# A change to a kernel

A Trainium2 kernel in raw Bass. Each change is traced through the code before it is run; then its result is given, and at the end why.

## The inputs

From the reference program:

~~~python
D_MODEL = 1024
BATCH = 1
SEQ = 256
DEPTH = 2
N_MEM = 256
MIX_HALF = D_MODEL // 2
A_HEADS = 4
A_HEAD_DIM = MIX_HALF // A_HEADS
DILATED_GROUPS = ((128, 1), (512, 4), (2048, 16))
PAD_MULTIPLE = 2048
RG_WIDTH = MIX_HALF
RG_BLOCKS = 4
RG_BLOCK_DIM = RG_WIDTH // RG_BLOCKS
RG_C = 8.0
CONV_WIDTH = 4
POOL_WINDOWS = (2, 4, 8, 16)
POOL_GROUP_DIM = D_MODEL // len(POOL_WINDOWS)
XA_HEADS = 4
XA_HEAD_DIM = D_MODEL // XA_HEADS
D_FF = 4 * D_MODEL
IN_COLS = 3 * MIX_HALF + 2 * RG_WIDTH
N_EVEN = (DEPTH + 1) // 2
N_ODD = DEPTH // 2
EPS = 1e-6
MEM_LEN = 256
HEAD_DIM = 64
N_CONV_GROUPS = 6
CONV_CH = N_CONV_GROUPS * HEAD_DIM
CONV_WIDTH_2 = 31
N_Q_HEADS = 6
N_KV_HEADS = 2
SWA_Q = N_Q_HEADS * HEAD_DIM
SWA_KV = N_KV_HEADS * HEAD_DIM
WINDOW = 128
BLOCK = 128
N_MEM_HEADS = 4
MEM_W = N_MEM_HEADS * HEAD_DIM
D_MIX = CONV_CH + SWA_Q + MEM_W
D_IN = 2 * CONV_CH + SWA_Q + 2 * SWA_KV + MEM_W
D_FF_2 = 2816
ROPE_THETA = 10000.0
_drawn_inputs = setup_inputs
def setup_inputs(seed=0):
    out = dict(first_inputs(seed))
    for name, value in second_inputs(seed + 1).items():
        if name != "x":
            out[name + "_2"] = value
    return out
def setup_inputs(seed=0):
    import zlib
    import numpy as np
    out = dict(_drawn_inputs(seed))
    spreads = {}
    factors = {'mem_norm_g': 8.0,
     'mix_norm_g': 4.711,
     'xattn_norm_g': 8.0,
     'ev_q_norm_g': 8.0,
     'ev_k_norm_g': 8.0,
     'ev_gate_a_b': 8.0,
     'ev_gate_x_b': 8.0,
     'xa_q_norm_g': 8.0,
     'xa_k_norm_g': 8.0,
     'ffn1_norm_2': 5.941,
     'mix_norm_2': 5.474,
     'conv_b_2': 3.491,
     'conv_ln_g_2': 18.051,
     'conv_ln_b_2': 21.975,
     'swa_q_norm_2': 8.0,
     'swa_k_norm_2': 8.0,
     'swa_sinks_2': 32.4,
     'mem_norm_2': 8.0,
     'mem_q_norm_2': 8.0,
     'mem_k_norm_2': 8.0,
     'ffn2_norm_2': 6.538}
    for name, (base, spread) in spreads.items():
        noise = np.random.default_rng([zlib.crc32(name.encode()), seed]).standard_normal(out[name].shape)
        drawn = base * np.exp(spread * noise) if base else spread * noise
        out[name] = __import__('jax').numpy.asarray(drawn.astype(out[name].dtype))
    for name, factor in factors.items():
        out[name] = (out[name] * factor).astype(out[name].dtype)
    return out
~~~

## The kernel

This version passes the check below. Parts that the changes do not touch are left out, as marked.

~~~python
from contextlib import ExitStack
import itertools
import concourse.bass as bass
from concourse import mybir
import numpy as np
F32, F32R, BF16, I32 = mybir.dt.float32, mybir.dt.float32r, mybir.dt.bfloat16, mybir.dt.int32
ACT, ALU, AX = mybir.ActivationFunctionType, mybir.AluOpType, mybir.AxisListType
P = 128
S, D = 256, 1024
NT, KC = S // P, D // P
EPS = 1e-6
UNIT = 2048
SLOTS, LOW_SLOTS = 4, 6
# ... lines 14 to 19 left out
    at, out = 0, {}
# ... lines 21 to 32 left out
CONST, N_CONST = _columns([("ident", P), ("ones", P), ("freq", 32)])
MS, RX, MM, RM, EM, EMM = (slice(a, a + 2) for a in (0, 2, 4, 6, 8, 10))
MSJ, RJ = slice(12, 14), slice(14, 16)
HEADS = 16
SOFT = 48
POSF = slice(80, 82)
WH = 10
W_NM, W_DEN, W_SINK, W_NSINK, W_VAR = 96, 116, 136, 148, slice(154, 156)
VECTOR_STEPS = frozenset(("conv_tap", "decay", "lam_step", "trig_step", "den", "rden", "rowmax", "hsum", "hgain", "rot_sin",
                          "rot_cos", "tap", "oscaled", "inverse", "em", "qgain", "pad", "ypad",
                          "scan_in", "scan", "fold", "joined_gain", "gelu", "qk_gain", "mq_gain", "xnew", "caffine"))
class Marks:
    def __init__(self, nc, ctx, known):
        self.nc, self.ctx, self.known = nc, ctx, known
        self.sems, self.counts, self.values = {}, {}, {}
    def sem(self, name):
        if name not in self.sems:
            self.sems[name] = self.ctx.enter_context(self.nc.semaphore(name))
            self.counts[name] = 0
        return self.sems[name]
    def mark(self, name, *key, n=1):
        signal = "vector_step" if name in VECTOR_STEPS else name
        sem = self.sem(signal)
        self.counts[signal] += n
        assert (name, key) not in self.values, (name, key)
        self.values[name, key] = self.counts[signal]
        return sem, n
    def landed(self, name, *key):
        return self.mark(name, *key, n=16)
    def at(self, name, *key):
        signal = "vector_step" if name in VECTOR_STEPS else name
        return self.sem(signal), self.known[name, key] if self.known else 1
class Buffers:
    def __init__(self, nc, ctx):
        def sb(name, shape, dt=F32):
            return ctx.enter_context(nc.sbuf_tensor(name, shape, dt))
        self.w_hi = sb("w_hi", [P, SLOTS, UNIT], F32R)
        with nc.sbuf_tensor("raw", [P, LOW_SLOTS, UNIT], F32) as came:
            self.came = came
        self.w_lo = sb("w_lo", [P, LOW_SLOTS, UNIT], F32R)
        self.x = sb("x", [P, KC, S])
        self.xT = sb("xT", [P, KC, 2, S], F32R)
        self.memT = sb("memT", [P, KC, 2, S], F32R)
        with nc.sbuf_tensor("arena", [P, 16, 1024], F32) as arena:
# ... lines 77 to 86 stand in the diff
        self.trig = sb("trig", [P, 2, NT, 32])
        self.ident_b = sb("ident_b", [P, P], BF16)
        self.neg_b = sb("neg_b", [P, 2, 512], BF16)
        self.pos_i = sb("pos_i", [P, NT], I32)
        self.pairs = sb("pairs", [P, 3 * 286])
        self.ps = ctx.enter_context(nc.psum_tensor("ps", [P, 8, 512], F32))
    def raw(self, u, cs):
        return self.came[:, u % LOW_SLOTS, cs]
    def lo(self, u, cs):
        return self.w_lo[:, u % LOW_SLOTS, cs]
# ... lines 97 to 102 stand in the diff
    def gain(self, name):
        return self.sm[:, SMALL["g_" + name]]
    def lp(self, name):
        return self.par[:, LAYER[name]]
    def slot2(self, a):
        return self.arena[:, a:a + 2, :]
    def flat2(self, a):
        return self.arena[:, a:a + 2, :].rearrange("p a n -> p (a n)")
    def quad(self, a):
        return self.arena[:, a, :].rearrange("p (c n) -> p c n", c=4)
    def half(self, a, j):
        return self.arena[:, a, 512 * j:512 * j + 512]
    def pair(self, bank):
        return self.ps[:, bank, :].rearrange("p (k n) -> p k n", k=2)
    def hid(self, j):
        return self.tmp[:, j, :].rearrange("p (k n) -> p k n", k=2)
    def pb(self, tag):
        return self.arena[:, {"at": 0, "xa": 12, "sw": 7}[tag[:2]], :]
    def ptb(self, tag):
        return self.arena[:, {"at": 1, "xa": 13, "sw": 8}[tag[:2]], :]
    def taps_of(self, block, s, g):
        if block == 2:
            at = P * (2 * s + g)
            return self.tmp.rearrange("p a n -> p (a n)")[:, at:at + P]
        j = 2 * SHARED * block + 2 * (s - SHIFTS + SHARED) + g
        place, at = ((5, P * j) if j < 8 else (15, 512 + P * (j - 8)) if j < 12 else ((j - 12) // 2, 768 + P * (j % 2)))
        return self.arena[:, place, at:at + P]
    def by_head(self, col, heads):
        n = len(heads) if col == W_SINK else WH
        return self.stat[:, col:col + NT * n].rearrange("p (t h) -> p t h", t=NT)[:, :, heads.start:heads.stop]
    def xr(self):
        return self.flat2(0)[:, 0:4 * 259].rearrange("p (c n) -> p c n", c=4)
    def sq(self, c):
        return self.ff[:, 2 + c % 4, :]
    def sq_pair(self, b):
        return self.ff[:, 2 + 2 * (b % 2):4 + 2 * (b % 2), :]
    def acc(self):
        return self.ff[:, 6, :]
    def acc_m(self):
        return self.ff[:, 7, :]
    def factor(self):
        return self.ff[:, 8, :]
    def acc_j(self):
        return self.ff[:, 9, :]
# ... lines 147 to 202 left out
        at, n = t * P * self.tiles(pair, 0), P * self.tiles(pair, t)
# ... lines 204 to 212 left out
        at, dst = b.ps[:, 6:8, 0:390], b.arena[:, 9, 0:768]
    else:
        at, dst = b.ps[:, 2:4, 0:260], b.arena[:, 10, 512:1024]
# ... lines 216 to 226 left out
def shared_sums(b):
    return b.ff[:, 0:2, :]
def by_parity(ap):
    return ap.rearrange("p (n q) -> p q n", q=2)
def tensor_program(nc, b, M):
    pe, ps, at, mark = nc.tensor, b.ps, M.at, M.mark
    ident = b.c("ident")
    def tile(out, u, j, src, k, first, last):
        cs = slice(j * P, j * P + P)
        pe.matmul(out, b.hi(u, cs), src[:, k, 0, :], start=first, stop=False)
        pe.matmul(out, b.lo(u, cs), src[:, k, 0, :], start=False, stop=False)
        return pe.matmul(out, b.hi(u, cs), src[:, k, 1, :], start=False, stop=last)
    def high_part(bank, u, j, src, k, first):
        pe.matmul(ps[:, bank, :].rearrange("p (a n) -> p a n", a=2), b.hi(u, slice(j * P, j * P + P)), src[:, k, :, :],
                  start=first, stop=False)
    def low_part(bank, u, j, src, k, last):
        return pe.matmul(ps[:, bank, 0:S], b.lo(u, slice(j * P, j * P + P)), src[:, k, 0, :], start=False, stop=last)
    def up_unit(u, bank, of=None):
        pe.wait_ge(*at("hi", u))
        if of is None:
# ... lines 247 to 249 left out
            pe.wait_ge(*at("lo", u))
# ... lines 251 to 253 left out
        else:
            for k in range(KC):
# ... lines 256 to 258 left out
                if k == 0:
                    pe.wait_ge(*at("lo", u))
# ... lines 261 to 263 left out
    def head_unit(u, bank, of=None):
        pe.wait_ge(*at("lo", u))
# ... lines 266 to 272 left out
    def rows_part(u, out, t, src, ks, pitch, off, first, last_k):
        ts, n = slice(t * P, t * P + P), out.shape[-1]
        for j, k in enumerate(ks):
            cs = slice(off + j * pitch, off + j * pitch + n)
            h, l = src[:, k, 0, ts], src[:, k, 1, ts]
            pe.matmul(out, h, b.hi(u, cs), start=(first and j == 0), stop=False)
            pe.matmul(out, h, b.lo(u, cs), start=False, stop=False)
            last = pe.matmul(out, l, b.hi(u, cs), start=False, stop=(last_k and j == len(ks) - 1))
        return last
    def rows_units(u0, banks, src, halves, n, per_unit, between=None):
        for i, k in enumerate(range(0, KC, per_unit)):
# ... lines 284 to 286 left out
            pe.wait_ge(*at("lo", u))
# ... lines 288 to 293 left out
    def value_unit(u, bank):
        pe.wait_ge(*at("lo", u))
# ... lines 296 to 298 left out
    def out_projection(u0, f, order, wait_chunk, before=None, first_banks=range(4)):
        for i, ks in enumerate(order):
            u = u0 + i
            pe.wait_ge(*at("lo", u))
            if i < 3:
                for j, k in enumerate(ks):
                    wait_chunk(k)
                    for bk in first_banks if i + j == 0 else range(4):
                        out = b.pair(4 + bk)
                        if before:
                            before(k, bk)
                        for h in range(2):
                            last = tile(out[:, h, :], u, 8 * j + 2 * bk + h, b.xT, k, i + j + h == 0, False)
            else:
                for k in ks:
                    wait_chunk(k)
                for bk in range(4):
                    out = b.pair(4 + bk)
                    for h in range(2):
                        for j, k in enumerate(ks):
                            last = tile(out[:, h, :], u, 8 * j + 2 * bk + h, b.xT, k, False, j == 1 and h == 1)
                    if bk < 3:
                        last.then_inc(*mark("xo", f, bk))
            last.then_inc(*mark("unit", u))
    def column_sums(name, src, bank, at_col=0):
        for t in range(NT):
            last = pe.matmul(ps[:, bank, at_col + t:at_col + t + 1], src[:, t * P:t * P + P], b.c("ones")[:, 0:1],
                             start=True, stop=True)
        last.then_inc(*mark("csum", name))
    def stream_sums(f, bank):
        rest = chunks_left(f)
        pe.wait_ge(*(at("sqsum_x0") if f == "x0" else at("sqsum", f, KC - 1 - len(rest))))
        if rest:
            pe.wait_ge(*at("sq", f, KC - 1))
        srcs = [b.acc()] + [b.sq(c) for c in rest]
        for t in range(NT):
            for n, src in enumerate(srcs):
                last = pe.matmul(ps[:, bank, t:t + 1], src[:, t * P:t * P + P], b.c("ones")[:, 0:1], start=(n == 0),
                                 stop=(n == len(srcs) - 1))
        last.then_inc(*mark("csum", f))
    def memory_sums(tag, bank):
        pe.wait_ge(*at("sqsum_m", tag))
        column_sums(tag, b.acc_m(), bank)
# ... lines 342 to 349 stand in the diff
        return last
    def key_columns(l, pair, banks, order=(0, 1), between=None):
        tag = f"xk{l}{pair}"
        for t in order:
            pe.wait_ge(*at("hrow", tag, t))
            if between and t == order[1]:
                between()
            chunk_transposes(banks[t], b.k_rows(pair)[:, t, :], 4).then_inc(*mark("ctr", tag, t))
    def scores(tag, i, hd, bank):
        masked = hd.get("neg") is not None
        for t in range(NT):
            n = P * seen(tag, t)
            out = ps[:, bank, t * S:t * S + n]
            if masked:
                pe.matmul(out, b.ident_b[:, :], hd["neg"][:, t * S:t * S + n], start=True, stop=False)
            for j, (q, k) in enumerate(zip(hd["q"], hd["k"])):
                last = pe.matmul(out, q[:, t * P:t * P + P], k[:, 0:n], start=(j == 0 and not masked),
                                 stop=(j == len(hd["q"]) - 1))
        last.then_inc(*mark("sc", tag, i))
    def turned(tag, i, bank):
        pb = b.pb(tag)[:, (i % 2) * 512:(i % 2) * 512 + 512].rearrange("p (t n) -> p t n", t=NT)
        pe.wait_ge(*at("pn", tag, i))
        for t in range(NT):
            for mm in range(seen(tag, t)):
                c = turned_column(tag, mm, t)
                last = pe.transpose(ps[:, bank, c:c + P], pb[:, t, mm * P:mm * P + P], ident)
        last.then_inc(*mark("pt", tag, i))
    def product(tag, i, hd, bank):
        ptb = b.ptb(tag)[:, (i % 2) * 512:(i % 2) * 512 + 512]
        pe.wait_ge(*at("ptc", tag, i))
        for cc, (p0, p1, off) in enumerate(hd["place"]):
            for mm in range(NT):
                t0 = mm if tag == "at0" else 0
                c, n = turned_column(tag, mm, t0), S - t0 * P
                last = pe.matmul(ps[p0:p1, bank, off + t0 * P:off + S], hd["v"](mm, cc), ptb[:, c:c + n],
                                 start=(mm == 0), stop=(mm == NT - 1))
        last.then_inc(*mark("pv", tag, i))
    def feed_forward(f, u, gated, after_first, after_second, in_down=None):
# ... lines 388 to 410 left out
        for oc in range(KC):
# ... lines 412 to 417 left out
            while done < per_out:
                run = range(done, min(per_out, done + 16 - at_tile % 16))
                j0 = at_tile % 16 - done
                pe.wait_ge(*at("hi", v))
                if in_one(f, oc):
                    pe.wait_ge(*at("lo", v))
                    for kc in run:
                        last = tile(ps[:, bank, 0:S], v, j0 + kc, b.hT, kc, kc == 0, kc == per_out - 1)
                else:
                    for kc in run:
                        if oc == 0 and kc % 2 == 0:
                            pe.wait_ge(*at("hlo", f, kc // 2))
                        high_part(bank, v, j0 + kc, b.hT, kc, kc == 0)
                    pe.wait_ge(*at("lo", v))
                    for kc in run:
                        last = low_part(bank, v, j0 + kc, b.hT, kc, kc == per_out - 1)
                at_tile += len(run)
                done += len(run)
                if at_tile % 16 == 0:
                    last.then_inc(*mark("unit", v))
                    v += 1
                elif done == per_out:
                    last.then_inc(*mark("oc", f, oc))
            if in_down and oc == 5:
                in_down()
    def nothing():
        pass
    def start_unit(u, bank):
        out = b.pair(bank)
        for half in range(2):
            pe.wait_ge(*at("hi_half", u, half))
            for k in range(4 * half, 4 * half + 4):
                if u == U_XR:
                    pe.wait_ge(*at("xlo", "x0", k))
                for h in range(2):
                    hi = b.hi(u, slice((2 * k + h) * P, (2 * k + h) * P + P))
                    for part in range(2):
                        pe.matmul(out[:, h, :], hi, b.xT[:, k, part, :], start=(k + h + part == 0), stop=False)
            pe.wait_ge(*at("lo_half", u, half))
            for k in range(4 * half, 4 * half + 4):
                for h in range(2):
                    lo = b.lo(u, slice((2 * k + h) * P, (2 * k + h) * P + P))
                    last = pe.matmul(out[:, h, :], lo, b.xT[:, k, 0, :], start=False, stop=(k == KC - 1 and h == 1))
        last.then_inc(*mark("unit", u))
    def idle_zeros(n):
        zeros = b.arena[:, 15, 0:512].bitcast(BF16)
        pe.wait_ge(*at("idle_zeros"))
        for i in range(n):
            pe.matmul(ps[:, 7, :], zeros[:, 0:P], zeros[:, 0:512], start=True, stop=True)
# ... lines 467 to 473 stand in the diff
    head_unit(U_G + 1, 3)
    pe.wait_ge(*at("factor", "x0"))
    def memory_sums_in_0(k):
        if k == 4:
            pe.wait_ge(*at("scaled", "xr", 0))
            memory_sums("mem1", 0)
    rows_units(U_QK, ((4, 5), (6, 7)), b.xT, 2, 512, 2, memory_sums_in_0)
    pe.wait_ge(*at("ms_m", "mem1"))
    pe.wait_ge(*at("conv", 3))
    pe.wait_ge(*at("d_gates"))
    gw = b.par[:, 0:1024].rearrange("p (g n) -> p g n", g=8)
    def gates(g):
        for ch in range(4):
            last = pe.matmul(ps[:, 2 + ch // 2, HALVES[ch % 2]], gw[:, 4 * g + ch, :], b.quad(2)[:, ch, :], start=True,
                             stop=True)
        last.then_inc(*mark("gmm", g))
    pe.wait_ge(*at("scaled", "gate", 1))
    gates(0)
    rows_units(U_V, ((0,), (1,)), b.xT, 1, 512, 4)
    pe.wait_ge(*at("sig", 0))
    gates(1)
    for name, off, bank in (("k", 512, 6), ("q", 0, 4)):
        for t in range(NT):
            pe.wait_ge(*at("hrow", "qk", t))
            if name == "k" and t == 0:
                pe.wait_ge(*at("hrow", "qk", 1))
            chunk_transposes(bank + t, b.slot2(10)[:, t, off:off + 512], 4).then_inc(*mark("ctr", name, t))
    def keys_pair(l, pair, banks):
        rows_units(U_KEYS[l][pair], ((banks[0],), (banks[1],)), b.memT, 1, 512, 4)
    pe.wait_ge(*at("vcopy", "at0", 1))
    keys_pair(0, 0, (0, 1))
    at0 = even_heads(b)
    pe.wait_ge(*at("mask"))
    pe.wait_ge(*at("col", "q", 1))
    pe.wait_ge(*at("kcol", "k", 1))
    scores("at0", 0, at0[0], 4)
    scores("at0", 1, at0[1], 5)
    value_unit(U_VALUES[0][0], 6)
# ... lines 512 to 522 left out
    pe.wait_ge(*at("lo", u))
    for t in range(NT):
        last = rows_part(u, ps[:, 6 + t, :], t, b.memT, [0, 1, 2, 3], 512, 0, True, False)
# ... lines 526 to 528 left out
    pe.wait_ge(*at("lo", u + 1))
    for t in range(NT):
        last = rows_part(u + 1, ps[:, 6 + t, :], t, b.memT, [4, 5, 6, 7], 512, 0, False, True)
# ... lines 532 to 552 left out
        tag, heads, bank, uq = f"xa{l}", cross_heads(l), (2, 3, 0, 1), U_Q[l]
# ... lines 554 to 601 left out
    def spread_in_6(f):
        return lambda: spread(f, 6)
    feed_forward("mlp0", U_FF[0], False, sums_in_6("mlp0"), spread_in_6("mlp0"))
    pe.wait_ge(*at("lo", U_POOL))
    for g in range(4):
        for j in range(2):
            pe.wait_ge(*at("xlo", "mix1", 2 * g + j))
        for t in range(NT):
            ts, out = slice(t * P, t * P + P), ps[:, 2 * t + g // 2, HALVES[g % 2]]
            for j in range(2):
                h, l = b.xT[:, 2 * g + j, 0, ts], b.xT[:, 2 * g + j, 1, ts]
                cs = slice((2 * g + j) * S, (2 * g + j) * S + S)
                pe.matmul(out, h, b.hi(U_POOL, cs), start=(j == 0), stop=False)
                pe.matmul(out, h, b.lo(U_POOL, cs), start=False, stop=False)
                last = pe.matmul(out, l, b.hi(U_POOL, cs), start=False, stop=(j == 1))
# ... lines 617 to 623 left out
        bank, off, g = kc // 2, (kc % 2) * S, kc // 2
        pe.matmul(ps[:, bank, off:off + S], b.slot2(6)[:, 0, kc * P:kc * P + P], am[:, 0, g, :], start=True, stop=False)
        last = pe.matmul(ps[:, bank, off + P:off + S], b.slot2(6)[:, 1, kc * P:kc * P + P], am[:, 1, g, P:S],
                         start=False, stop=True)
# ... lines 628 to 644 left out
    for l in range(2):
# ... lines 646 to 662 left out
        spread(mx, 4)
# ... lines 664 to 671 left out
        pe.wait_ge(*at("lo", u0 + L_MK))
# ... lines 673 to 675 left out
        pe.wait_ge(*at("scaled", f"conv{l}", 2))
# ... lines 677 to 679 left out
        pe.wait_ge(*at("lo", u0 + L_MV))
# ... lines 681 to 694 left out
        def window_turned(i):
            pe.wait_ge(*at("ex", tag, i))
            for side in range(2):
                for t in range(NT):
                    for mm in range(W.tiles(i, t)):
                        c = W.column(i, mm, t)
                        last = pe.transpose(ps[:, 2 * (i % 2) + side, c:c + P], W.p[i % 2][:, t, side, mm * P:mm * P + P], ident)
# ... lines 702 to 741 left out
        def memory_columns(name, rows):
            pe.wait_ge(*at("hrow", f"{name}{l}", 1))
            for t in range(NT):
                for j in range(2):
                    last = pe.transpose(ps[:, 5, (2 * t + j) * P:(2 * t + j + 1) * P], rows[:, t, j * P:(j + 1) * P], ident)
            last.then_inc(*mark("ctr", f"{name}{l}"))
        memory_columns("mk", W.mk_rows)
        def rows_turned(group):
            rows = window_rows(b, group)[1]
            pe.wait_ge(*at("orow", l, group.start))
            for k in range(len(group) // 2):
                bank = 0 if group == MEM else (6, 6, 7)[k]
                for t in range(NT):
                    last = pe.transpose(ps[:, bank, (k % 2) * S + t * P:(k % 2) * S + t * P + P], rows[:, t, k * P:k * P + P],
                                        ident)
# ... lines 757 to 785 left out
        def conv_sums():
            pe.wait_ge(*at("third", l))
            pe.wait_ge(*at("taps", l))
            for k in range(3):
                last = pe.matmul(ps[:, 3, 0:S], b.c("ones"), yc[:, k, :], start=(k == 0), stop=(k == 2))
            last.then_inc(*mark("chsum", l))
        def conv_variance():
            pe.wait_ge(*at("csq", l))
            for t in range(NT):
                for k in range(3):
                    last = pe.matmul(ps[:, 1, t:t + 1], lt[:, k, t * P:t * P + P], b.c("ones")[:, 0:1], start=(k == 0),
                                     stop=(k == 2))
            last.then_inc(*mark("csum", f"conv{l}"))
# ... lines 799 to 803 left out
        def before(k, bk):
# ... lines 805 to 811 left out
            if (k, bk) == (3, 3):
                spread(f"conv{l}", 1)
        out_projection(u0 + L_WO, fb, ((0, 1), (2, 3), (4, 5), (6, 7)), chunk, before, (2, 3, 0, 1))
        feed_forward(fb, u0 + L_FFB, True, sums_in_6(fb), spread_in_6(fb), memory_2(1) if l == 0 else None)
    def output_rows(c):
        pe.wait_ge(*at("xg", c))
        for t in range(NT):
            last = pe.transpose(ps[:, 2 * t + c // 4, (c % 4) * P:(c % 4) * P + P],
                                b.tmp[:, c // 2, (c % 2) * S + t * P:(c % 2) * S + t * P + P], ident)
# ... lines 821 to 824 left out
    for t in range(NT):
        pe.matmul(ps[:, 4, t:t + 1], b.acc()[:, t * P:t * P + P], b.c("ones")[:, 0:1], start=(t == 0), stop=False)
    pe.wait_ge(*at("sq", "out", KC - 1))
    for t in range(NT):
        last = pe.matmul(ps[:, 4, t:t + 1], b.sq(KC - 1)[:, t * P:t * P + P], b.c("ones")[:, 0:1], start=False, stop=(t == 1))
# ... lines 830 to 840 left out
def scalar_program(nc, b, M, d):
    act, ps, at, mark, landed = nc.scalar, b.ps, M.at, M.mark, M.landed
    done_units = [0]
    def highs(upto):
        while done_units[0] <= prepared(upto):
# ... lines 846 to 849 left out
            act.activation(b.hi(u, slice(0, width(u))), b.raw(u, slice(0, width(u))), ACT.Copy).then_inc(*mark("hi", u))
# ... lines 851 to 855 left out
    def x_chunk(f, c):
# ... lines 857 to 865 left out
        if f == "ffn1_1":
# ... lines 867 to 869 left out
            act.activation(b.ff[:, 2 + c % 2, :], b.x[:, c, :], ACT.Square).then_inc(*mark("sq", f, c))
            act.activation(b.ff[:, 4 + c % 2, :], b.x[:, c, :], ACT.Square,
# ... lines 872 to 883 left out
    def factor(f, bank):
        act.wait_ge(*at("spread", f))
        if f == "ffn1_1":
            act.activation(b.ff[:, 1, :], ps[:, bank, S:2 * S], ACT.Copy).then_inc(*mark("factor_j"))
        act.activation(b.factor(), ps[:, bank, 0:S], ACT.Copy).then_inc(*mark("factor", f))
    def second_half(u, tmp, bank, name, j, free=None):
# ... lines 890 to 897 left out
    def summed_squares(tag, srcs, junks, ready, col, heads):
        n = 512 // heads
        for t in range(NT):
            act.wait_ge(*at(*ready[t]))
            for h in range(heads):
                c = col + t * heads + h
# ... lines 904 to 906 left out
    def exponentials(tag, i, bank, factors=None, sink=None):
# ... lines 908 to 950 left out
    def feed_forward(f, u, gated, nxt, spare=None):
# ... lines 952 to 976 left out
        for dn, oc in enumerate(down_ends(gated)):
            v = u + (2 * n if gated else n) + dn
            if oc is not None:
                if not in_one(f, oc):
# ... lines 981 to 983 left out
                    act.activation(b.ff[:, 0, :], ps[:, 4 + oc % 4, S:2 * S], ACT.Copy).then_inc(*mark("ohalf", f, oc))
# ... lines 985 to 996 left out
    for half in range(2):
# ... lines 998 to 1002 left out
        act.activation(b.hi(0, cs), b.raw(0, cs), ACT.Copy).then_inc(*mark("hi_half", U_XR, half))
        if half == 0:
            act.dma_start(b.cst[:, :], d["const"]).then_inc(*landed("d_ident"))
    for half in range(2):
        cs = slice(1024 * half, 1024 * half + 1024)
        act.wait_ge(*at(f"d_second{half}"))
        act.activation(b.hi(1, cs), b.raw(1, cs), ACT.Copy).then_inc(*mark("hi_half", U_XR + 1, half))
# ... lines 1010 to 1028 left out
    act.wait_ge(*at("d_ident"))
    act.activation(b.ident_b[:, :], b.c("ident"), ACT.Copy)
# ... lines 1031 to 1061 left out
    for t in range(NT):
        act.activation(b.arena[:, 7, t * 512:t * 512 + 512], ps[:, t, :], ACT.Copy,
                       scale=b.stat[:, RX][:, t:t + 1]).then_inc(*mark("vcopy", "at0", t))
# ... lines 1065 to 1114 left out
        tag, uq, uo, bank = f"xa{l}", U_Q[l], U_O[l], (2, 3, 0, 1)
# ... lines 1116 to 1154 left out
    def rotary(i):
        act.wait_ge(*at("trig_arg", i))
        act.activation(b.trig[:, i, :, :].rearrange("p a n -> p (a n)"), b.ff[:, 7, 128:192],
# ... lines 1158 to 1165 left out
    for t in range(NT):
        act.activation(b.slot2(6)[:, t, :].rearrange("p (a n) -> p a n", a=2), ps[:, 2 * t:2 * t + 2, :], ACT.Copy,
                       scale=b.stat[:, RX][:, t:t + 1]).then_inc(*mark("zrow", t))
# ... lines 1169 to 1204 left out
    for l in range(2):
# ... lines 1206 to 1224 left out
        act.wait_ge(*at("scaled", f"conv{l}", 2))
# ... lines 1226 to 1240 left out
        for t, bank in enumerate((7, 4)):
            act.wait_ge(*at("tile0", u0 + L_MQ + 1) if t == 0 else at("unit", u0 + L_MQ + 1))
            act.activation(W.v[:, t, :, 0:64], ps[:, bank, 256:384].rearrange("p (h c) -> p h c", h=2), ACT.Copy,
                           scale=b.stat[:, RX][:, t:t + 1]).then_inc(*mark("vcopy", f"sw{l}", t))
# ... lines 1245 to 1351 left out
    for t in range(NT):
        act.activation(b.tmp[:, 4 + 2 * t, :], ps[:, 2 * t, :], ACT.Copy,
                       scale=b.stat[:, RX][:, t:t + 1]).then_inc(*mark("done_left", t))
    act.wait_ge(*at("done_left", 1))
    act.dma_start(d["out"][P:2 * P, 0:512], b.tmp[:, 6, :]).then_inc(*landed("d_out_b"))
def vector_program(nc, b, M, d):
    dve, ps, at, mark = nc.vector, b.ps, M.at, M.mark
    done_units = [1]
    def lows(upto):
        while done_units[0] <= prepared(upto):
            u = done_units[0]
            done_units[0] += 1
            cs = slice(0, width(u))
            dve.wait_ge(*at("hi", u))
            dve.tensor_tensor(b.lo(u, cs), b.raw(u, cs), b.hi(u, cs).bitcast(F32), ALU.subtract).then_inc(*mark("lo", u))
    def gain_of(f):
        return b.g1("g_joined") if f == "ffn1_1" else b.gain(f)
    def x_low(f, c):
        dve.wait_ge(*at("xhi", f, c))
        dve.scalar_tensor_tensor(b.xT[:, c, 1, :], b.x[:, c, :], gain_of(f)[:, c:c + 1], b.xT[:, c, 0, :].bitcast(F32),
                                 ALU.mult, ALU.subtract).then_inc(*mark("xlo", f, c))
    def x_pairs(f, u0):
        def add(bk):
            dve.wait_ge(*(at("xo", f, bk) if bk < 3 else at("unit", u0 + 3)))
            xs = b.x[:, 2 * bk:2 * bk + 2, :]
            dve.tensor_tensor(xs, b.pair(4 + bk), xs, ALU.add).then_inc(*mark("xadd", f, 2 * bk + 1))
        def low(bk):
            x_low(f, 2 * bk)
            x_low(f, 2 * bk + 1)
        add(0)
        add(1)
        low(0)
        add(2)
        low(1)
        add(3)
        low(2)
        low(3)
    def mean(f, bank):
        dve.wait_ge(*at("csum", f))
        dve.tensor_scalar(b.stat[:, EM], ps[:, bank, 0:2], EPS / D, EPS * EPS, ALU.mult, ALU.add).then_inc(*mark("em", f))
        dve.tensor_scalar(b.stat[:, MS], ps[:, bank, 0:2], 1.0 / D, EPS, ALU.mult, ALU.add).then_inc(*mark("ms", f))
    def memory_mean(tag, bank):
# ... lines 1394 to 1399 stand in the diff
            dve.reciprocal(b.stat[:, RX], b.stat[:, MS]).then_inc(*mark("inverse", f))
# ... lines 1401 to 1412 stand in the diff
        dve.tensor_tensor(dst, ps[:, bank:bank + 2, 0:S], tmp, ALU.add).then_inc(*mark(label, *(
            (name, j) if label != "u32" else (name[:-1], j))))
    def wide_factor(n):
        return b.factor().unsqueeze(1).broadcast_to([P, n, S])
    def scaled(dst, name, j, u, bank, of):
        dve.wait_ge(*at("factor", of))
        dve.wait_ge(*at("unit", u))
        dve.tensor_tensor(dst, b.pair(bank), wide_factor(2), ALU.mult).then_inc(*mark("scaled", name, j))
    def memory_low(tag, src, c):
        dve.wait_ge(*at("mhi", tag, c))
        dve.scalar_tensor_tensor(b.memT[:, c, 1, :], src[:, c, :], b.gain(tag)[:, c:c + 1], b.memT[:, c, 0, :].bitcast(F32),
                                 ALU.mult, ALU.subtract).then_inc(*mark("mlo", tag, c))
    def chunk_sum(tag, sq, dst, done):
        dve.tensor_tensor(sq[:, 0:4, :], sq[:, 0:4, :], sq[:, 4:8, :], ALU.add).then_inc(*mark("fold", tag, 0))
        dve.wait_ge(*at("fold", tag, 0))
        dve.tensor_tensor(sq[:, 0:2, :], sq[:, 0:2, :], sq[:, 2:4, :], ALU.add).then_inc(*mark("fold", tag, 1))
        dve.wait_ge(*at("fold", tag, 1))
        dve.tensor_tensor(dst, sq[:, 0, :], sq[:, 1, :], ALU.add).then_inc(*done)
    def memory_squares(tag, sq):
        dve.wait_ge(*at("msq", tag))
        chunk_sum(tag, sq, b.acc_m(), mark("sqsum_m", tag))
    def head_norms(tag, dsts, srcs, junks, heads, width, col, em, em_ready, gain_row=None, between=None, summed=False):
        def hv(ap):
            return ap.rearrange("p (h c) -> p h c", h=heads)
        dve.wait_ge(*at(*em_ready))
        for t in range(NT):
            ss = b.stat[:, col + t * heads:col + (t + 1) * heads]
            dve.wait_ge(*at("hsq", tag, t))
            if not summed:
                dve.tensor_reduce(ss, hv(junks[t]), AX.X, ALU.add).then_inc(*mark("hsum", tag, t))
                dve.wait_ge(*at("hsum", tag, t))
            dve.tensor_scalar(ss, ss, 1.0 / width, b.stat[:, em][:, t:t + 1], ALU.mult, ALU.add).then_inc(*mark("hms", tag, t))
        if between:
            between()
        for t in range(NT):
            dve.wait_ge(*at("hroot", tag, t))
            ss = b.stat[:, col + t * heads:col + (t + 1) * heads]
            dve.tensor_tensor(hv(dsts[t]), hv(srcs[t]), ss.unsqueeze(2).broadcast_to([P, heads, width]),
                              ALU.mult).then_inc(*mark("hrow", tag, t))
# ... lines 1452 to 1458 left out
    def largest(tag, i, bank, sink=None):
# ... lines 1460 to 1495 left out
    def head_low(tag, i, ks, bank):
        n = ks.stop - ks.start
        dve.wait_ge(*at("ohi", tag, i))
        dve.tensor_tensor(b.xT[:, ks, 1, :], ps[:, bank, 0:n * S].rearrange("p (k n) -> p k n", k=n),
                          b.xT[:, ks, 0, :].bitcast(F32), ALU.subtract).then_inc(*mark("olo", tag, i))
    def feed_forward(f, u, gated, nxt, spare=None, in_up=None):
        n = FF2_UPS if gated else FF1_UPS
        for j in range(n):
# ... lines 1504 to 1542 left out
            dve.tensor_tensor(b.hT[:, 2 * j:2 * j + 2, 1, :], h32, b.hT[:, 2 * j:2 * j + 2, 0, :].bitcast(F32),
                              ALU.subtract).then_inc(*mark("hlo", f, j))
            if gated:
                lows(v + 4)
            if in_up:
                in_up(j)
        s = b.ff[:, 1, :]
        for dn, oc in enumerate(down_ends(gated)):
            v = u + (2 * n if gated else n) + dn
            if oc is not None:
                if in_one(f, oc):
                    dve.wait_ge(*out_ready(M, f, u, gated, oc))
                    dve.wait_ge(*at("xadd", nxt, oc - 1))
                    dve.tensor_tensor(s, ps[:, 4 + oc % 4, 0:S], b.factor(), ALU.mult).then_inc(*mark("oscaled", f, oc))
                else:
                    dve.wait_ge(*at("ohalf", f, oc))
                    dve.tensor_tensor(s, ps[:, 4 + oc % 4, 0:S], b.ff[:, 0, :], ALU.add).then_inc(*mark("osum", f, oc))
                    dve.wait_ge(*at("osum", f, oc))
                    dve.tensor_tensor(s, s, b.factor(), ALU.mult).then_inc(*mark("oscaled", f, oc))
                dve.wait_ge(*at("oscaled", f, oc))
                xs = b.x[:, oc, :]
                dve.scalar_tensor_tensor(xs, s, 0.5 if gated else 1.0, xs, ALU.mult, ALU.add).then_inc(*mark("xadd", nxt, oc))
                if oc == KC - 1 and nxt != "out":
                    x_low(nxt, oc)
            lows(v + 3)
            if oc is not None and oc < KC - 1 and nxt != "out":
                x_low(nxt, oc)
            if spare:
                spare(dn)
    dve.wait_ge(*at("d_small"))
    for half in range(2):
        for c in range(4 * half, 4 * half + 4):
            x_low("x0", c)
        cs = slice(1024 * half, 1024 * half + 1024)
        dve.wait_ge(*at("hi_half", U_XR, half))
        dve.tensor_tensor(b.lo(0, cs), b.raw(0, cs), b.hi(0, cs).bitcast(F32),
                          ALU.subtract).then_inc(*mark("lo_half", U_XR, half))
    for half in range(2):
        cs = slice(1024 * half, 1024 * half + 1024)
        dve.wait_ge(*at("hi_half", U_XR + 1, half))
# ... lines 1583 to 1588 stand in the diff
    lows(2)
    dve.memset(b.xr()[:, :, 0:3], 0.0).then_inc(*mark("pad"))
    raw1, sq1 = b.raw_mem(None)
    xr_in, gate4 = b.xr()[:, :, 3:259], b.quad(8)
    lows(3)
    mean("x0", 4)
    diagonal("x0")
    for c in range(4):
        memory_low("mem1", raw1, c)
    lows(4)
    for c in range(4, KC):
        memory_low("mem1", raw1, c)
    for j in range(2):
        scaled(xr_in[:, 2 * j:2 * j + 2, :], "xr", j, U_XR + j, j, "x0")
    lows(5)
    memory_squares("mem1", sq1)
    dve.wait_ge(*at("scaled", "xr", 1))
    dve.wait_ge(*at("pad"))
    cw = b.g1("conv_w")
    def even_conv(ch):
        xc = b.quad(2)[:, ch, :]
        dve.tensor_scalar(xc, b.xr()[:, ch, 0:S], cw[:, ch:ch + 1], b.g1("conv_b")[:, ch:ch + 1], ALU.mult,
                          ALU.add).then_inc(*mark("conv_tap", ch, 0))
        for j in range(1, 4):
            dve.wait_ge(*at("conv_tap", ch, j - 1))
            i = dve.scalar_tensor_tensor(xc, b.xr()[:, ch, j:j + S], cw[:, 4 * j + ch:4 * j + ch + 1], xc, ALU.mult,
                                         ALU.add)
            i.then_inc(*(mark("conv", ch) if j == 3 else mark("conv_tap", ch, j)))
    even_conv(0)
    lows(6)
    lam, ab, ee, zz, neg = b.g1("lam"), b.rg[:, 1, :], b.rg[:, 2, :], b.rg[:, 3, :], b.rg[:, 0, :]
    dve.tensor_scalar(neg, lam, -1.0, None, ALU.mult).then_inc(*mark("lam_step", "neg"))
    dve.wait_ge(*at("lam_step", "neg"))
    dve.tensor_tensor(ab, lam, neg, ALU.max).then_inc(*mark("lam", "abs"))
    for j in range(2):
        scaled(gate4[:, 2 * j:2 * j + 2, :], "gate", j, U_G + j, 2 + j, "x0")
    lows(7)
    memory_mean("mem1", 0)
    gate, gtmp = b.arena[:, 8, :], b.arena[:, 9, :]
# ... lines 1628 to 1650 left out
    for t in range(NT):
        dve.wait_ge(*at("ctr", "q", t))
        dve.tensor_scalar(b.quad(6)[:, :, t * P:t * P + P], ps[:, 4 + t, :].rearrange("p (k n) -> p k n", k=4),
                          b.g1("ev_q")[:, 0:1], None, ALU.mult).then_inc(*mark("col", "q", t))
# ... lines 1655 to 1685 left out
    dve.tensor_tensor(b.xT[:, 0:4, 1, :], b.quad(8), b.xT[:, 0:4, 0, :].bitcast(F32), ALU.subtract).then_inc(*mark("ylo"))
# ... lines 1687 to 1692 left out
        tag, uq, uo, bank = f"xa{l}", U_Q[l], U_O[l], (2, 3, 0, 1)
# ... lines 1694 to 1742 left out
    ang, kk, red, posf = b.ff[:, 7, 0:64], b.ff[:, 7, 64:128], b.ff[:, 7, 128:192], b.stat[:, POSF]
# ... lines 1744 to 1804 left out
    for l in range(2):
# ... lines 1806 to 1810 left out
        def stream_normed(j):
# ... lines 1812 to 1814 left out
            for c in range(4 * j - 4, 4 * j):
                dve.scalar_tensor_tensor(b.x[:, c, :], b.x[:, c, :], b.gain("final_0")[:, c:c + 1], b.ff[:, 1, :], ALU.mult,
# ... lines 1817 to 1824 left out
        def conv_scaled(j):
            dve.wait_ge(*at("factor", mx))
            dve.wait_ge(*at("unit", u0 + L_CONV + j))
            dve.tensor_tensor(z6[:, 2 * j:2 * j + 2, :], b.pair(j), wide_factor(2),
                              ALU.mult).then_inc(*mark("scaled", f"conv{l}", j))
# ... lines 1830 to 1875 left out
        dve.tensor_tensor(x1, r3, r2, ALU.subtract)
# ... lines 1877 to 1908 left out
                dve.tensor_tensor(den, sums, b.by_head(W_SINK, SWA), ALU.add).then_inc(*mark("den", tag, 0))
                dve.wait_ge(*at("den", tag, 0))
            dve.reciprocal(den, den if group == SWA else sums).then_inc(*mark("rden", tag, group.start))
            dve.wait_ge(*at("rden", tag, group.start))
            for t in range(NT):
                o = dve.tensor_tensor(dst[:, t, :].rearrange("p (h c) -> p h c", h=n), src[:, t, :, 0:64],
                                      den[:, t, :].unsqueeze(2).broadcast_to([P, n, 64]), ALU.mult)
            o.then_inc(*mark("orow", l, group.start))
        def row_lows(group):
            dve.wait_ge(*at("ohi", tag, group.start))
            parts = ((slice(3, 5), b.pair(0)),) if group == MEM else ((slice(0, 2), b.pair(6)), (slice(2, 3), ps[:, 7:8, 0:S]))
            for ks, src in parts:
                o = dve.tensor_tensor(b.xT[:, ks, 1, :], src, b.xT[:, ks, 0, :].bitcast(F32), ALU.subtract)
            o.then_inc(*mark("olo", tag, group.start))
        lows(u0 + L_MQ + 4)
        run_taps(12)
        soft(2)
        run_taps(9)
        soft(3)
        sink_arguments()
        lows(u0 + L_MK + 3)
        run_taps(5)
        soft(4)
        normalized_rows(SWA)
        run_taps(4)
        lows(u0 + L_MV + 3)
        run_taps(3)
        row_lows(SWA)
        run_taps(2)
        normalized_rows(MEM)
        run_taps(2 * VECTOR_TAPS)
        dve.wait_ge(*at("second", l))
        for ch in range(2):
            dve.wait_ge(*at("tap", l, VECTOR_TAPS - 1, ch))
        dve.tensor_tensor(yc[:, 0:2, :], yc[:, 0:2, :], shared_sums(b), ALU.add).then_inc(*mark("taps", l))
        row_lows(MEM)
        dve.wait_ge(*at("chsum", l))
        dve.scalar_tensor_tensor(yc, ps[:, 3, 0:S].unsqueeze(1).broadcast_to([P, 3, S]), -1.0 / 384, yc, ALU.mult,
                                 ALU.add).then_inc(*mark("centred", l))
# ... lines 1948 to 1956 stand in the diff
            dve.tensor_tensor(yc[:, k, :], yc[:, k, :], ps[:, 1, 0:S], ALU.mult).then_inc(*mark("cnormed", l, k))
        for k in range(3):
            dve.wait_ge(*at("cnormed", l, k))
            dve.tensor_scalar(ya[:, k, :], yc[:, k, :], b.lp("ln_g")[:, k:k + 1], b.lp("ln_b")[:, k:k + 1],
                              ALU.mult, ALU.add).then_inc(*mark("caffine", l, k))
        def conv_gate(k):
            dve.wait_ge(*at("caffine", l, k))
            dve.wait_ge(*at("csg", l, k))
            dve.tensor_tensor(ya[:, k, :], ya[:, k, :], lt[:, k, :], ALU.mult).then_inc(*mark("conv_gate", l, k))
        def conv_low(k):
            dve.wait_ge(*at("ychi", l, k))
            dve.tensor_tensor(b.xT[:, 5 + k, 1, :], ya[:, k, :], b.xT[:, 5 + k, 0, :].bitcast(F32),
                              ALU.subtract).then_inc(*mark("yclo", l, k))
        conv_gate(0)
        conv_gate(1)
        conv_low(0)
        conv_gate(2)
        conv_low(1)
        conv_low(2)
        lows(u0 + L_WO + 4)
        x_pairs(fb, u0 + L_WO)
        lows(u0 + L_WO + 6)
        feed_forward(fb, u0 + L_FFB, True, "ffn1_1" if l == 0 else "out", memory_in_down(1) if l == 0 else None)
    dve.wait_ge(*at("csum", "out"))
    dve.tensor_scalar(b.stat[:, MS], ps[:, 4, 0:2], 1.0 / D, EPS, ALU.mult, ALU.add).then_inc(*mark("ms", "out"))
    dve.wait_ge(*at("root", "out"))
    dve.wait_ge(*at("yrows", KC - 1))
    for t in range(NT):
        dve.tensor_scalar(b.tmp[:, 5 + 2 * t, :], ps[:, 2 * t + 1, :], b.stat[:, RX][:, t:t + 1], None,
                          ALU.mult).then_inc(*mark("done_right", t))
def gpsimd_program(nc, b, M):
    pool, at, mark = nc.gpsimd, M.at, M.mark
    def power(dst, src, n, done):
        pool.tensor_tensor(dst, src, b.mhalf[:, 0:n], ALU.pow).then_inc(*done)
    def root(f):
        pool.wait_ge(*at("ms", f))
        power(b.stat[:, RX], b.stat[:, MS], 2, mark("root", f))
    def memory_root(tag):
        pool.wait_ge(*at("ms_m", tag))
        power(b.stat[:, RM], b.stat[:, MM], 2, mark("root", tag))
    def head_roots(tag, col, heads):
        for t in range(NT):
            pool.wait_ge(*at("hms", tag, t))
            ss = b.stat[:, col + t * heads:col + (t + 1) * heads]
# ... lines 2001 to 2018 left out
    def joined_sums():
        f = "ffn1_1"
        for c in range(KC):
            for name, acc, src, done in (("sq", b.acc(), b.ff[:, 2 + c % 2, :], mark("sqsum", f, c)),
                                         ("sq_j", b.acc_j(), b.ff[:, 4 + c % 2, :], mark("sqsum_j", c))):
# ... lines 2024 to 2058 left out
    pool.wait_ge(*at("conv", 3))
# ... lines 2060 to 2072 left out
    for l in range(2):
# ... lines 2074 to 2079 left out
        if l:
            pool.wait_ge(*at("ms", fa))
            power(b.stat[:, RJ], b.stat[:, MS], 2, mark("root", "joined"))
            pool.wait_ge(*at("ms_j"))
            power(b.stat[:, RX], b.stat[:, MSJ], 2, mark("root", fa))
# ... lines 2085 to 2089 left out
        for ones in (W.v, W.mv):
            fill = pool.memset(ones[:, :, :, 64:65], 1.0)
# ... lines 2092 to 2096 left out
        power(b.stat[:, W_VAR], b.stat[:, W_VAR], 2, mark("root", f"conv{l}"))
# ... lines 2098 to 2102 left out
    sp, at, landed = nc.sync, M.at, M.landed
# ... lines 2104 to 2152 left out
def _layout(i):
# ... lines 2154 to 2228 left out
    const = np.zeros((P, N_CONST), np.float32)
    put(const, CONST, "ident", np.eye(P))
    put(const, CONST, "ones", 1.0)
    freq = np.float32(10000.0) ** (-np.arange(0, 64, 2, dtype=np.float32) / np.float32(64))
    put(const, CONST, "freq", freq)
# ... lines 2234 to 2260 left out
~~~

## The check

Each version is built for the chip and then run in the instruction-level simulator with its race detector on. The run must end, and the outputs must be finite and agree with the reference within bounds. A version can fail by a data race, a semaphore race, a deadlock, NaN or inf, wrong values, a read of memory that it has not written, or a refusal by the build. The simulator fills memory that was never written with NaN and refuses most reads of bytes that still belong to an earlier tile.

## Change 1, to the kernel above

~~~diff
--- before.py
+++ after.py
@@ -77,10 +77,15 @@
             self.arena = arena
         self.hT = sb("hT", [P, 32, 2, S], F32R)
         self.tmp = sb("tmp", [P, 8, 512])
-        self.ff = sb("ff", [P, 10, S])
+        with nc.sbuf_tensor("ff", [P, 10, S], F32) as ff:
+            self.ff = ff
+        self.ff_r = sb("ff_r", [P, 10, S], F32R)
+        self.diag = self.ff_r[:, 2:6, :].rearrange("p (a n) s -> p a n s", a=2)
         self.par = sb("par", [P, 1024])
         self.sm = sb("sm", [P, N_SMALL])
-        self.cst = sb("cst", [P, N_CONST])
+        with nc.sbuf_tensor("cst", [P, N_CONST], F32) as cst:
+            self.cst = cst
+        self.cst_r = sb("cst_r", [P, N_CONST], F32R)
         self.stat = sb("stat", [P, 156])
         self.mhalf = sb("mhalf", [P, 8])
         self.rg = sb("rg", [P, 8, 4])
@@ -97,6 +102,8 @@
     def hi(self, u, cs):
         return self.w_hi[:, u % SLOTS, cs]
     def c(self, name):
+        if name == "ones":
+            return self.cst_r[:, CONST[name]].bitcast(F32)
         return self.cst[:, CONST[name]]
     def g1(self, name):
         return self.sm[:, SMALL[name]]
@@ -342,8 +349,10 @@
     def spread(f, bank):
         pe.wait_ge(*at("diag", f))
         n = 2 if f == "ffn1_1" else 1
-        pe.matmul(ps[:, bank, 0:n * S], b.c("ones"), b.ff[:, 2:2 + n, :].rearrange("p a n -> p (a n)"), start=True,
-                  stop=True).then_inc(*mark("spread", f))
+        for part in range(2):
+            last = pe.matmul(ps[:, bank, 0:n * S], b.cst_r[:, CONST["ones"]], b.diag[:, part, 0:n, :].rearrange("p a n -> p (a n)"),
+                             start=(part == 0), stop=(part == 1))
+        last.then_inc(*mark("spread", f))
     def chunk_transposes(bank, rows, n):
         for j in range(n):
             last = pe.transpose(ps[:, bank, j * P:j * P + P], rows[:, j * P:(j + 1) * P], ident)
@@ -467,7 +476,7 @@
     idle_zeros(20)
     start_unit(U_XR, 0)
     start_unit(U_XR + 1, 1)
-    pe.wait_ge(*at("d_ident"))
+    pe.wait_ge(*at("ones"))
     stream_sums("x0", 4)
     head_unit(U_G, 2)
     spread("x0", 4)
@@ -1394,6 +1403,15 @@
         dve.wait_ge(*at("csum", tag))
         dve.tensor_scalar(b.stat[:, EMM], ps[:, bank, 0:2], EPS / D, EPS * EPS, ALU.mult, ALU.add)
         dve.tensor_scalar(b.stat[:, MM], ps[:, bank, 0:2], 1.0 / D, EPS, ALU.mult, ALU.add).then_inc(*mark("ms_m", tag))
+    def split_diagonal(f, a, col):
+        for t in range(NT):
+            hi = b.diag[:, 0, a, t * P:t * P + P]
+            dve.tensor_scalar(hi, b.c("ident"), b.stat[:, col][:, t:t + 1], None, ALU.mult).then_inc(*mark("diag_hi", f, a, t))
+        for t in range(NT):
+            hi, lo = (b.diag[:, part, a, t * P:t * P + P] for part in range(2))
+            dve.wait_ge(*at("diag_hi", f, a, t))
+            i = dve.scalar_tensor_tensor(lo, b.c("ident"), b.stat[:, col][:, t:t + 1], hi.bitcast(F32), ALU.mult, ALU.subtract)
+        return i
     def diagonal(f, squared=False):
         if squared:
             dve.wait_ge(*at("ms", f))
@@ -1401,12 +1419,10 @@
             dve.wait_ge(*at("inverse", f))
         else:
             dve.wait_ge(*at("root", f))
-        for t in range(NT):
-            i = dve.tensor_scalar(b.ff[:, 2, t * P:t * P + P], b.c("ident"), b.stat[:, RX][:, t:t + 1], None, ALU.mult)
+        i = split_diagonal(f, 0, RX)
         if f == "ffn1_1":
             dve.wait_ge(*at("root", "joined"))
-            for t in range(NT):
-                i = dve.tensor_scalar(b.ff[:, 3, t * P:t * P + P], b.c("ident"), b.stat[:, RJ][:, t:t + 1], None, ALU.mult)
+            i = split_diagonal(f, 1, RJ)
         i.then_inc(*mark("diag", f))
     def halves_sum(dst, tmp, bank, label, name, j):
         dve.wait_ge(*at("half", name, j))
@@ -1583,6 +1599,8 @@
         dve.tensor_tensor(b.lo(1, cs), b.raw(1, cs), b.hi(1, cs).bitcast(F32),
                           ALU.subtract).then_inc(*mark("lo_half", U_XR + 1, half))
     done_units[0] = 2
+    dve.wait_ge(*at("d_ident"))
+    dve.tensor_copy(b.cst_r[:, CONST["ones"]], b.cst[:, CONST["ones"]]).then_inc(*mark("ones"))
     dve.wait_ge(*at("xsq", 0))
     dve.wait_ge(*at("xsq", 1))
     chunk_sum("x0", b.flat2(12).rearrange("p (k n) -> p k n", k=KC), b.acc(), mark("sqsum_x0"))
@@ -1948,9 +1966,7 @@
         dve.wait_ge(*at("csum", f"conv{l}"))
         dve.tensor_scalar(b.stat[:, W_VAR], ps[:, 1, 0:2], 1.0 / 384, EPS, ALU.mult, ALU.add).then_inc(*mark("cms", l))
         dve.wait_ge(*at("root", f"conv{l}"))
-        for t in range(NT):
-            g = dve.tensor_scalar(b.ff[:, 2, t * P:t * P + P], b.c("ident"), b.stat[:, W_VAR][:, t:t + 1], None, ALU.mult)
-        g.then_inc(*mark("diag", f"conv{l}"))
+        split_diagonal(f"conv{l}", 0, W_VAR).then_inc(*mark("diag", f"conv{l}"))
         lows(u0 + L_WO + 3)
         dve.wait_ge(*at("spread", f"conv{l}"))
         for k in range(3):
~~~

### Trace

1. The diff, hunk by hunk.
- Hunk 1: `ff` and `cst` are opened in `with` blocks that close at once. `ff_r` [128, 10, 256] F32R and `cst_r` [128, N_CONST] F32R are allocated right after them. `diag` views rows 2:6 of `ff_r` as [p, part, n, s].
- Hunk 2: `b.c("ones")` now reads `cst_r` bitcast to F32.
- Hunk 3: `spread` issues two accumulating F32R matmuls into `ps[:, bank, 0:n*S]`, with mark `spread` on the second.
- Hunk 4: the PE wait `d_ident` becomes a wait on `ones`.
- Hunk 5: new `split_diagonal`, new semaphore `diag_hi`.
- Hunk 6: `diagonal` calls it for RX (a=0) and RJ (a=1).
- Hunk 7: DVE waits `d_ident`, copies the ones columns from `cst` to `cst_r`, marks `ones`.
- Hunk 8: the conv diagonal uses `split_diagonal` with W_VAR.

2. Addresses. The form repeats `raw`/`w_lo`: `with nc.sbuf_tensor("raw", ...)` closes, and `w_lo` of the same shape follows. In `lows`, `b.lo(u, cs)` is written from `b.raw(u, cs)`, both at `u % LOW_SLOTS`, which reads as one range under two names. By the same sequence `ff_r` lies on `ff` (10 x 256 x 4 = 10240 B per partition) and `cst_r` on `cst` ((128+128+32) x 4 = 1152 B). No space is added. The allocator's code is not printed.

3. Rows of `diag`. With `(a n)`, a=2, over rows 2..5: part 0 is rows 2, 3 and part 1 is rows 4, 5. So hi(a=0)=row 2, hi(a=1)=row 3, lo(a=0)=row 4, lo(a=1)=row 5. The old code wrote row 2, and row 3 for `ffn1_1`. New bytes touched: row 4 always, row 5 for `ffn1_1`. In `spread`, n=1 reads row 2 then row 4, 256 columns; n=2 reads rows 2:4 then 4:6, 512 columns = 2 KiB, one bank. `start=(part == 0)` opens one group and part 1 adds on the same columns; the product is ones x (hi + lo), the old value.

4. Operand legality. Both matmul operands are F32R from F32R tensors. Each was written under its F32R name by a DVE instruction: `diag` by `split_diagonal`, ones by the `tensor_copy`. `scalar_tensor_tensor(lo, ident, scalar, hi.bitcast(F32))` has its SBUF inputs all at partition 0, so the quadrant rule of the Trainium skill, "VectorE: DVE Perf Modes", is met. The other users of `b.c("ones")` get an F32 view beside F32 sources, so dtypes agree.

5. The ones copy. Who writes `cst_r` ones before its first read? The DVE copy, after `wait_ge(d_ident)`, the full 16 of the `cst` DMA. Source and destination are the same 128 columns with no offset, so there is no partial overlap. The first PE read is `stream_sums("x0", 4)`, behind `pe.wait_ge(*at("ones"))`. That wait also carries `d_ident` to the PE for `ident`, since the copy completes after the DMA. Cycle? Before the copy DVE waits on `d_small`, `xhi`, `hi_half`, `d_ident`; the DMA is issued by ACT after `hi_half` 0. None of the printed waits needs PE past `start_unit(U_XR + 1, 1)`. `cst` ident columns 0:128 are untouched by the copy.

6. `diag_hi` counts. The name is not in `VECTOR_STEPS`, so it has its own semaphore, raised only by DVE. For `x0`: values 1, 2; lo(t=0) waits >=1, lo(t=1) waits >=2. For `ffn1_1`: four marks, keys (f,0,0), (f,0,1), (f,1,0), (f,1,1), all distinct. The read of hi on the same engine is therefore guarded by a semaphore. `diag` sits on the last lo write; the earlier lo writes precede it on the same FIFO queue, the way the old mark covered two writes.

7. Row 4 against the squares. `sq(c)` is row `2 + c % 4`: chunks 0, 4 use row 2, chunks 2, 6 row 4, chunks 3, 7 row 5. Can lo overwrite a square still to be read? `diagonal(f)` waits `root` or `ms`, which follows `mean`, which waits `csum f`. `stream_sums` waits `sqsum` for the summed chunks and `sq f 7`, and reads the remaining squares itself before marking `csum`. All readers of the `sq f` squares in rows 2..5 finish before `csum f`. For `ffn1_1`, rows 4, 5 hold the joined squares; lo(a=0) is written after `root fa`, which follows `ms_j` on the pool queue, hence the joined sum. This direction closes through the `csum` chain.

8. The next squares against the PE read of rows 4, 5. ACT rewrites these rows in `x_chunk(nxt, c)`, after `xadd`. In `feed_forward` those adds use `b.factor()`, produced by `factor(f)` after `act.wait_ge(spread f)`, and `spread` now rides on the part-1 matmul. In the conv path DVE waits `spread conv{l}` before `cnormed`, and `x_pairs` comes later. Names: a square written under `ff` precedes each read under `ff`, and both `diag` halves are fully rewritten under `ff_r` (t=0, 1 cover columns 0:256) before each `spread`.

9. Other tenants of row 4 while a diagonal is written. Printed uses of `ff`: rows 0, 1 (`ohalf`, `s`, `shared_sums`, `factor_j`), rows 6, 7, 8, 9 (`acc`, `acc_m` and trig, `factor`, `acc_j`). None is row 4 or 5 apart from the squares. The definitions of `yc`, `ya`, `lt`, the `W` buffers and the users of `sq_pair` are left out, so whether one of them lives in row 4 during the conv diagonal cannot be read here. For `x0` the squares are in `flat2(12)` of the arena, not `ff`.

10. Removed blocks. The three removed `tensor_scalar` loops held no waits; the `root` waits in front of them stay. Does DVE have `ident` in time? It now waits `d_ident` itself before `diagonal("x0")`. After `split_diagonal`, the next DVE instructions (`memory_low`, `lows`) touch `memT` and weights only. A later rewrite of RX by pool follows the next `ms`, a DVE mark behind these reads.

11. Precision. hi is the F32R rounding of ident x r, and lo = ident x r - hi, so hi + lo restores r closely; 1.0 is exact. Off-diagonal entries give 0 in both parts.

12. Weighing. No printed line shows an unordered access, an unwritten read or an illegal operand. The riskiest new access is the lo write into row 4 (and row 5 for `ffn1_1`), shared with the squares; it is closed on one side by the waits upstream of `root` (step 7), and on the other by the waits on `spread` (step 8). Remaining doubt lies in unprinted tenants of row 4 and in how the builder treats the in-place F32R copy of ones. The forecast is that the version passes.

Verdict before the run: it passes the check (chance of passing: 70 in 100).

### Result

The version passed the check. It also gave the right result on a Trainium2 chip.

## Why change 1 passed

A near version read memory that it had not written, or went out of bounds:

~~~text
RuntimeError: Attempt to read data for sbuf tensor cst (id: 19) accessed memory that's potentially conflicting with
  - cst_r (line 68, 
~~~

From that version to this one:

~~~diff
--- before.py
+++ after.py
@@ -103,4 +103,6 @@
         return self.w_hi[:, u % SLOTS, cs]
     def c(self, name):
+        if name == "ones":
+            return self.cst_r[:, CONST[name]].bitcast(F32)
         return self.cst[:, CONST[name]]
     def g1(self, name):
@@ -1599,5 +1601,5 @@
     done_units[0] = 2
     dve.wait_ge(*at("d_ident"))
-    dve.tensor_copy(b.cst_r[:, CONST["ones"]], b.c("ones")).then_inc(*mark("ones"))
+    dve.tensor_copy(b.cst_r[:, CONST["ones"]], b.cst[:, CONST["ones"]]).then_inc(*mark("ones"))
     dve.wait_ge(*at("xsq", 0))
     dve.wait_ge(*at("xsq", 1))
~~~

The fragile place is the name under which the ones columns are read. `cst` is opened in a `with` block that closes at once, and `cst_r` follows with the same shape, so both names cover one range; the message confirms it by calling a read of `cst` "potentially conflicting with" `cst_r`. After `dve.tensor_copy(b.cst_r[:, CONST["ones"]], ...)` columns 128:256 were last written as `cst_r`. The check refuses most reads of bytes that belong to another tensor; the message shows it for a read of `cst`.

In the near version `c` always returned `self.cst[:, CONST[name]]`. The matmuls of `stream_sums`, `column_sums`, `conv_sums` and `conv_variance` therefore read ones as `cst` after the copy. The message names no instruction; the first refused read is likely in `stream_sums("x0", 4)`, directly behind `pe.wait_ge(*at("ones"))`. In the original kernel these reads were safe because only the DMA wrote `cst`.

Two lines keep this version right. `if name == "ones": return self.cst_r[:, CONST[name]].bitcast(F32)` moves every later reader to the name that wrote last. The copy takes `b.cst[:, CONST["ones"]]` as its source, the name the DMA wrote. `ident` and `freq` stay under `cst`, and the copy leaves their columns alone. Whether the near version would have been wrong on a chip: not run.

The trace in hindsight. Step 5 decided it: writer of `cst_r` ones, then first reader behind `ones`. It did not state that a `cst` read after the copy is refused, and step 12 ranked row 4 riskier. Step 7 is right that `diagonal(f)` waits `root` or `ms`; it only omits that the squared branch then waits `inverse` too. Step 9 holds for the printed lines and left the unprinted tenants open; step 7's joined-sum chain rested on left-out lines. Step 10 is false in "touch `memT` and weights only": `memory_low` also reads `raw1` and `b.gain(tag)`, which did not affect the result. Step 2 guessed the aliasing; the message confirms it for `cst`. The pass settles both doubts of step 12: row 4 tenants and the in-place F32R copy.

To carry over. When a change lays a second tensor name (an F32R twin) over existing SBUF bytes and writes through it, list every later reader of those columns and check that each reads under the name that wrote last, helper accessors included.
